# A change to a kernel

A Trainium2 kernel in raw Bass. Each change is traced through the code before it is run; then its result is given, and at the end why.

## The inputs

From the reference program:

~~~python
D_MODEL = 1024
BATCH = 1
SEQ = 512
DEPTH = 1
HEAD_DIM = 64
FOX_HEADS = 4
DIFF_HEADS = 4
DIL_HEADS = 8
FOX_W = FOX_HEADS * HEAD_DIM
DIFF_W = DIFF_HEADS * HEAD_DIM
DIL_W = DIL_HEADS * HEAD_DIM
MIX_W = FOX_W + DIFF_W + DIL_W
DIFF_QK_DIM = HEAD_DIM // 2
IN_COLS = 3 * MIX_W + FOX_HEADS
Q_BLOCK = 128
DIL_CONFIGS = ((128, 1), (512, 4), (2048, 16))
MEM_TOKENS = 256
MEM_HEADS = 4
MEM_HEAD_DIM = D_MODEL // MEM_HEADS
D_FF = 2816
CONV_WIDTH = 3
ALPHA = (2 * DEPTH) ** 0.25
BETA = (8 * DEPTH) ** -0.25
LN_EPS = 1e-5
NEG_INF = -1e30
FORGET_BIAS_INIT = 3.0
kernel_name = 'hybrid_fox_diff_dilated_postnorm_decoder'
_drawn_inputs = setup_inputs
def setup_inputs(seed: int = 0) -> dict:
    key = jax.random.key(seed)
    ks = jax.random.split(key, 24)
    f32 = jnp.float32
    nrm = lambda k, shape, scale: jax.random.normal(k, shape, f32) * scale
    gain = lambda k, shape: 1.0 + 0.02 * jax.random.normal(k, shape, f32)
    return {
        'x': jax.random.normal(ks[0], (BATCH, SEQ, D_MODEL), f32),
        'mem': jax.random.normal(ks[1], (BATCH, MEM_TOKENS, D_MODEL), f32),
        'w_in': nrm(ks[2], (DEPTH, D_MODEL, IN_COLS), D_MODEL ** -0.5),
        'b_f': FORGET_BIAS_INIT + nrm(ks[3], (DEPTH, FOX_HEADS), 0.1),
        'lambda_q1': nrm(ks[4], (DEPTH, DIFF_QK_DIM), 0.1),
        'lambda_k1': nrm(ks[5], (DEPTH, DIFF_QK_DIM), 0.1),
        'lambda_q2': nrm(ks[6], (DEPTH, DIFF_QK_DIM), 0.1),
        'lambda_k2': nrm(ks[7], (DEPTH, DIFF_QK_DIM), 0.1),
        'diff_norm_g': gain(ks[8], (DEPTH, HEAD_DIM)),
        'w_o': nrm(ks[9], (DEPTH, MIX_W, D_MODEL), MIX_W ** -0.5 * BETA),
        'ln1_g': gain(ks[10], (DEPTH, D_MODEL)),
        'ln1_b': nrm(ks[11], (DEPTH, D_MODEL), 0.02),
        'w_mq': nrm(ks[12], (DEPTH, D_MODEL, D_MODEL), D_MODEL ** -0.5),
        'w_mkv': nrm(ks[13], (DEPTH, D_MODEL, 2 * D_MODEL), D_MODEL ** -0.5),
        'w_mo': nrm(ks[14], (DEPTH, D_MODEL, D_MODEL), D_MODEL ** -0.5 * BETA),
        'ln2_g': gain(ks[15], (DEPTH, D_MODEL)),
        'ln2_b': nrm(ks[16], (DEPTH, D_MODEL), 0.02),
        'w_up': nrm(ks[17], (DEPTH, D_MODEL, 2 * D_FF), D_MODEL ** -0.5),
        'conv_w': nrm(ks[18], (DEPTH, CONV_WIDTH, 1, 2 * D_FF), CONV_WIDTH ** -0.5),
        'conv_b': nrm(ks[19], (DEPTH, 2 * D_FF), 0.02),
        'w_down': nrm(ks[20], (DEPTH, D_FF, D_MODEL), D_FF ** -0.5 * BETA),
        'ln3_g': gain(ks[21], (DEPTH, D_MODEL)),
        'ln3_b': nrm(ks[22], (DEPTH, D_MODEL), 0.02),
    }
def setup_inputs(seed=0):
    import zlib
    import numpy as np
    out = dict(_drawn_inputs(seed))
    spreads = {}
    factors = {'b_f': 64.0,
     'lambda_q1': 5.396,
     'lambda_k1': 6.806,
     'lambda_q2': 8.0,
     'lambda_k2': 8.0,
     'diff_norm_g': 23.374,
     'ln1_g': 2.785,
     'ln1_b': 2.704,
     'ln2_g': 2.726,
     'ln2_b': 2.734,
     'conv_b': 6.616,
     'ln3_g': 7.534,
     'ln3_b': 7.754}
    for name, (base, spread) in spreads.items():
        noise = np.random.default_rng([zlib.crc32(name.encode()), seed]).standard_normal(out[name].shape)
        drawn = base * np.exp(spread * noise) if base else spread * noise
        out[name] = __import__('jax').numpy.asarray(drawn.astype(out[name].dtype))
    for name, factor in factors.items():
        out[name] = (out[name] * factor).astype(out[name].dtype)
    return out
~~~

## The kernel

This version passes the check below. Parts that the changes do not touch are left out, as marked.

~~~python
from contextlib import ExitStack
import numpy as np
import concourse.bass as bass
from concourse import mybir
F32 = mybir.dt.float32
F32R = mybir.dt.float32r
I32 = mybir.dt.int32
ALU = mybir.AluOpType
ACT = mybir.ActivationFunctionType
AX = mybir.AxisListType
P = 128
SEQ = 512
D = 1024
MEM = 256
HD = 64
FOX, DIFF, DIL = 4, 4, 8
FOX_W, DIFF_W, DIL_W = FOX * HD, DIFF * HD, DIL * HD
HEADS = FOX + DIFF + DIL
D_FF = 2816
MEM_HEADS = 4
TT = SEQ // P
KT = D // P
MT = MEM // P
FT = D_FF // P
UNIT = 2048
VEC_PART = 1536
HALF = 512
ALPHA = 2.0 ** 0.25
LN_EPS = 1e-5
NEG = -1e30
BIG = 3e38
LAM_INIT = 0.2
N_SLOPES = DIFF + DIL
SLOPES = [float(np.float32(2.0 ** (-8.0 * j / N_SLOPES))) for j in range(1, N_SLOPES + 1)]
DIFF_SLOPES = SLOPES[::N_SLOPES // DIFF]
DIL_SLOPES = [s for j, s in enumerate(SLOPES) if j % (N_SLOPES // DIFF)]
PHASES = [("v", "tm", 4, 4), ("qk", "fm", 8, 2), ("mv", "tm", 4, 2), ("wo", "tm", 4, 4),
# ... lines 38 to 44 left out
N_UNITS = _u
SHARED = [UNIT0["v"], UNIT0["v"] + 1, UNIT0["mk"] + 2, UNIT0["mk"] + 3]
DOWN_KT = [4, 4, 4, 4, 3, 3]
DOWN_K0 = [0, 4, 8, 12, 16, 19]
def chunks_through(phase, n):
    return CHUNK0[phase] + CHUNKS[phase] * n
HEAD_ORDER = [FOX + h for h in range(DIFF)] + list(range(FOX)) + list(range(FOX + DIFF, HEADS))
STEPS = [(hp, i) for hp in range(HEADS) for i in range(TT)]
N_STEPS = len(STEPS)
def is_diff(hp):
    return hp < DIFF
def is_fox(hp):
    return DIFF <= hp < DIFF + FOX
def maps_of(s):
    return [2 * s, 2 * s + 1] if is_diff(STEPS[s][0]) else [DIFF * TT + s]
N_MAPS = maps_of(N_STEPS - 1)[-1] + 1
def bias_item(s):
    hp, i = STEPS[s]
    if is_diff(hp):
        return hp
    if is_fox(hp):
        return DIFF + (hp - DIFF) * TT + i
    return DIFF + FOX * TT + hp - DIFF - FOX
N_ITEMS = bias_item(N_STEPS - 1) + 1
LAST_MAP_OF_ITEM = [max(maps_of(s)[-1] for s in range(N_STEPS) if bias_item(s) == n) for n in range(N_ITEMS)]
HEAD_BLOCKS = TT * (TT + 1) // 2
def prob_place(m):
    s = next(t for t in range(N_STEPS) if m in maps_of(t))
    hp, i = STEPS[s]
    slot = maps_of(s).index(m) if is_diff(hp) else (hp - DIFF) % 2
    before = s - TT if is_diff(hp) or hp == DIFF else s - 2 * TT
    return (slot * HEAD_BLOCKS + i * (i + 1) // 2) * P, before
FILL = 3
FILL_STARTS = [0, 9, 38, 47]
FILL_STEPS = 3 * KT // FILL
AHEAD = 2
PAIR_LAG = 10
TURN_OF_STEP, TURN_OF_PAIR = {}, {}
# ... lines 83 to 86 left out
STEP_OF_TURN = {t: s for s, t in TURN_OF_STEP.items()}
PAIR_OF_TURN = {t: p for p, t in TURN_OF_PAIR.items()}
S_BANKS = [4, 5, 0]
FILL_BANK = 1
T_BANKS = [6, 7]
O_BANKS = [2, 3]
X_S_BANKS = [4, 5, 2, 3]
X_AHEAD = 2
def qk_place(hp, j):
    head = HEAD_ORDER[hp]
    if is_diff(hp):
        h = head - FOX
        return 4 + h // 2, 6 + h // 2, (h % 2) * HD + j * HD // 2, HD // 2
    if is_fox(hp):
        return head // 2, 2 + head // 2, (head % 2) * HD, HD
    g = head - FOX - DIFF
    tile = 8 + 4 * (g // 4) + (g % 4) // 2
    return tile, tile + 2, (g % 2) * HD, HD
def build_layer(nc, x, mem, w_in, b_f, lq1, lk1, lq2, lk2, diff_g, w_o, ln1_g, ln1_b, w_mq, w_mkv,
# ... lines 106 to 109 left out
    def sb(name, shape, dt=F32, stack=ctx):
        return stack.enter_context(nc.sbuf_tensor(name, shape, dt))
    def sem(name):
        return ctx.enter_context(nc.semaphore(name))
    with ctx:
        x_tok = sb("x_tok", [P, TT, D])
        act_hi = sb("act_hi", [P, KT, SEQ], F32R)
        act_lo = sb("act_lo", [P, KT, SEQ], F32R)
# ... lines 118 to 168 left out
        ps = ctx.enter_context(nc.psum_tensor("ps", [P, 8, HALF], F32))
        mem_tok = scratch[:, :, :].rearrange("p a b -> p (a b)").rearrange("p (m d) -> p m d", m=MT)
        side_rows = side[:, :, :].rearrange("p a b -> p (a b)").rearrange("p (r f) -> p r f", f=P)
        lam_in = side_rows[:, 8, :].rearrange("p (r d) -> p r d", r=4)
        side_gain = side[:, :, :].rearrange("p a b -> p (a b)").rearrange("p (m d) -> p m d", m=2)
        def rms_t(p):
            return qk_t[:, 4 + p, :]
# ... lines 176 to 215 left out
        mq_evac = sem("mq_evac")
        mem_turned = sem("mem_turned")
        mem_hi_done = sem("mem_hi_done")
        mem_lo_done = sem("mem_lo_done")
        mk_turned = sem("mk_turned")
        mk_ready = sem("mk_ready")
        qk_done = sem("qk_done")
        scored = sem("scored")
        exp_done = sem("exp_done")
        mixed = sem("mixed")
        turned = sem("turned")
        prob_t_ready = sem("prob_t_ready")
        pv_done = sem("pv_done")
        normed = sem("normed")
        squared = sem("squared")
        rms_summed = sem("rms_summed")
        rms_scaled = sem("rms_scaled")
        o_rmsed = sem("o_rmsed")
        o_hi_done = sem("o_hi_done")
        o_lo_done = sem("o_lo_done")
        res_done = [sem(f"res_done{n}") for n in range(3)]
        var_ready = [sem(f"var_ready{n}") for n in range(3)]
        rstd_ready = [sem(f"rstd_ready{n}") for n in range(3)]
        z_ready = [sem(f"z_ready{n}") for n in range(2)]
        z_turned = [sem(f"z_turned{n}") for n in range(2)]
        y_by_act = [sem(f"y_by_act{n}") for n in range(2)]
        y_by_vec = [sem(f"y_by_vec{n}") for n in range(2)]
        z_hi_done = [sem(f"z_hi_done{n}") for n in range(2)]
        z_lo_done = [sem(f"z_lo_done{n}") for n in range(2)]
        ln_applied = [sem(f"ln_applied{n}") for n in range(3)]
        neg_mean_ready = sem("neg_mean_ready")
        last_z_ready = sem("last_z_ready")
        last_gained = sem("last_gained")
        last_half_gained = sem("last_half_gained")
        last_half_done = sem("last_half_done")
        xs_done = sem("xs_done")
        x_maxed = sem("x_maxed")
        x_exp_done = sem("x_exp_done")
        x_scaled = sem("x_scaled")
        xp_turned = sem("xp_turned")
        xp_t_ready = sem("xp_t_ready")
        xo_done = sem("xo_done")
        xo_hi_done = sem("xo_hi_done")
        xo_lo_done = sem("xo_lo_done")
        tap2_done = sem("tap2_done")
        tap1_done = sem("tap1_done")
        conv_done = sem("conv_done")
        gelu_done = sem("gelu_done")
        gated = sem("gated")
        gate_hi_done = sem("gate_hi_done")
        gate_lo_done = sem("gate_lo_done")
        mask_step = sem("mask_step")
        count_ready = sem("count_ready")
        count_ln = sem("count_ln")
        dil_mask_made = sem("dil_mask_made")
        lam_summed = sem("lam_summed")
        eps_set = sem("eps_set")
        vec_step = sem("vec_step")
        act_step = sem("act_step")
        def fm_src(w, c0, n):
            return w[0].rearrange("(k p) c -> p k c", p=P)[:, :, bass.ds(c0, n)]
        def tm_src(w, k0, nk, c0, n):
            return w[0].rearrange("(k p) c -> p k c", p=P)[:, k0:k0 + nk, bass.ds(c0, n)]
        def fm_slot(t, s):
            return t[:, s, :].rearrange("p (k c) -> p k c", k=KT)
        def tm_slot(t, s, nk=4):
            return t[:, s, 0:nk * HALF].rearrange("p (k c) -> p k c", k=nk)
        doubled = [UNIT0["v"], UNIT0["v"] + 1]
        def loaded_value(u):
            return 16 * (u // 2 + 1 + sum(1 for d in doubled if d % 2 == u % 2 and d <= u))
        FQ, FK, FV, FF = 0, FOX_W, 2 * FOX_W, 3 * FOX_W
        DQ = FF + FOX
        DK, DV = DQ + DIFF_W, DQ + 2 * DIFF_W
        CQ = DQ + 3 * DIFF_W
        CK, CV = CQ + DIL_W, CQ + 2 * DIL_W
        block = ctx.enter_context(nc.Block())
        @block.sync
        def _(sp):
            def load(u, dst, src):
                if u >= 2:
                    sp.wait_ge(split_done, u - 1)
                if u - 2 in SHARED:
                    sp.wait_ge(vec_split, SHARED.index(u - 2) + 1)
                sp.dma_start(dst, src).then_inc(raw_loaded[u % 2], 16)
            def load_tm_halves(phase, w, c0):
                for h in range(2):
                    for k in range(2):
                        load(UNIT0[phase] + 2 * h + k, tm_slot(raw, k), tm_src(w, 4 * k, 4, c0 + HALF * h, HALF))
            sp.dma_start(x_tok[:, 0, :], x[0, 0:P, :]).then_inc(x_loaded[0], 16)
            for k in range(2):
                load(UNIT0["v"] + k, tm_slot(raw, k)[:, :, 0:FOX_W], tm_src(w_in, 4 * k, 4, FV, FOX_W))
                sp.dma_start(tm_slot(raw, k)[:, :, FOX_W:HALF],
                             tm_src(w_in, 4 * k, 4, DV, DIFF_W)).then_inc(raw_loaded[k], 16)
                for t in range(1, TT if k == 0 else 1):
                    sp.dma_start(x_tok[:, t, :], x[0, t * P:(t + 1) * P, :]).then_inc(x_loaded[t], 16)
            for k in range(2):
                load(UNIT0["v"] + 2 + k, tm_slot(raw, k), tm_src(w_in, 4 * k, 4, CV, HALF))
# ... lines 313 to 316 left out
            sp.wait_ge(scored, N_MAPS)
            sp.dma_start(side_gain[:, 0, :], ln1_g.to_broadcast([P, D])).then_inc(gains_loaded[0], 16)
            sp.dma_start(side_gain[:, 1, :], ln1_b.to_broadcast([P, D])).then_inc(gains_loaded[0], 16)
            load_tm_halves("mk", w_mkv, 0)
            for n in range(4):
                load(UNIT0["mq"] + n, fm_slot(raw, n % 2), fm_src(w_mq, 256 * n, 256))
            sp.wait_ge(ln_applied[0], TT)
            sp.dma_start(side_gain[:, 0, :], ln2_g.to_broadcast([P, D])).then_inc(gains_loaded[1], 16)
            sp.dma_start(side_gain[:, 1, :], ln2_b.to_broadcast([P, D])).then_inc(gains_loaded[1], 16)
            load_tm_halves("mo", w_mo, 0)
            u0 = UNIT0["up"]
# ... lines 328 to 337 left out
            sp.wait_ge(gate_lo_done, 2 + FT)
            sp.dma_start(side_gain[:, 0, :], ln3_g.to_broadcast([P, D])).then_inc(gains_loaded[2], 16)
            sp.dma_start(side_gain[:, 1, :], ln3_b.to_broadcast([P, D])).then_inc(gains_loaded[2], 16)
            for t in range(TT - 1):
                sp.wait_ge(ln_applied[2], t + 1)
                sp.dma_start(out[0, t * P:(t + 1) * P, :], x_tok[:, t, :]).then_inc(stored, 16)
            for h in range(2):
                sp.wait_ge(last_half_done, h + 1)
                sp.dma_start(out[0, (TT - 1) * P:, HALF * h:HALF * (h + 1)],
                             x_tok[:, TT - 1, HALF * h:HALF * (h + 1)]).then_inc(stored, 16)
            sp.wait_ge(stored, 16 * (TT + 1))
        @block.gpsimd
        def _(pool):
# ... lines 351 to 364 left out
            def split(u, s, free_chunks):
                c0 = VEC_PART if u in SHARED else 0
                pool.wait_ge(raw_loaded[s], loaded_value(u))
                if free_chunks is not None:
                    pool.wait_ge(dense_done, free_chunks)
                pool.tensor_scalar(w_hi[:, s, c0:], raw[:, s, c0:], 1.0, 0.0, ALU.mult, ALU.add).then_inc(hi_split, 1)
                pool.wait_ge(hi_split, u + 1)
                pool.tensor_tensor(w_lo[:, s, c0:], raw[:, s, c0:], w_hi[:, s, c0:].bitcast(F32),
                                   ALU.subtract).then_inc(split_done, 1)
# ... lines 374 to 377 left out
            def split_units(first, last):
                for u in range(first, last):
                    split(u, u % 2, chunks_to[u - 1] if u >= 2 else None)
            split_units(0, UNIT0["mv"] + 2)
            def make_bias(n):
# ... lines 383 to 388 left out
                if DIFF <= n < DIFF + FOX * TT:
# ... lines 390 to 394 left out
                    pool.tensor_scalar(slot[:, 0:w], causal[:, SEQ - w:SEQ], forget_q[:, i, h:h + 1], 1.0,
                                       ALU.add, ALU.mult).then_inc(bias_scaled, 1)
                    pool.wait_ge(bias_scaled, n + 1)
                    pool.tensor_tensor(slot[:, 0:w], slot[:, 0:w], scratch[:, h, 0:w],
                                       ALU.subtract).then_inc(bias_made, 1)
                    return
                if n < DIFF:
                    slope, mask = DIFF_SLOPES[n], causal
                    pool.wait_ge(masks_made, 4)
                else:
                    slope, mask = DIL_SLOPES[n - DIFF - FOX * TT], dil_mask
                    pool.wait_ge(dil_mask_made, 1)
                pool.tensor_scalar(slot, dist[:, :], -slope, 1.0, ALU.mult, ALU.mult).then_inc(bias_scaled, 1)
                pool.wait_ge(bias_scaled, n + 1)
                pool.tensor_tensor(slot, slot, mask[:, :], ALU.add).then_inc(bias_made, 1)
            for n in range(N_ITEMS):
                make_bias(n)
                if n in (DIFF + FOX * TT, DIFF + FOX * TT + 1):
                    u = UNIT0["mv"] + 2 + n - DIFF - FOX * TT
                    split_units(u, u + 1)
            split_units(UNIT0["wo"], UNIT0["up"])
            rounded = pool.alloc_register("rounded")
            u0 = UNIT0["up"]
            pool.reg_mov(rounded, u0)
            with pool.Fori(0, FT // 2) as t:
                for s in range(2):
                    u = u0 + s
                    pool.wait_ge(raw_loaded[s], 16 * t + loaded_value(u))
                    pool.wait_ge(dense_done, 4 * t + (chunks_to[u0] + 2 * (s - 1)))
                    pool.reg_add(rounded, rounded, 1)
                    pool.tensor_scalar(w_hi[:, s, :], raw[:, s, :], 1.0, 0.0, ALU.mult, ALU.add).then_inc(hi_split, 1)
                    pool.wait_ge(hi_split, rounded)
                    pool.tensor_tensor(w_lo[:, s, :], raw[:, s, :], w_hi[:, s, :].bitcast(F32),
                                       ALU.subtract).then_inc(split_done, 1)
            u0 = UNIT0["down"]
            with pool.Fori(0, 2) as h:
                for n in range(6):
                    u, s, w = u0 + n, n % 2, DOWN_KT[n] * HALF
                    pool.wait_ge(raw_loaded[s], 48 * h + loaded_value(u))
                    pool.wait_ge(dense_done, chunks_to[u - 1])
                    pool.wait_ge(dense_done, 24 * h + (chunks_to[u0] + 4 * (n - 1)))
                    pool.reg_add(rounded, rounded, 1)
                    pool.tensor_scalar(w_hi[:, s, 0:w], raw[:, s, 0:w], 1.0, 0.0, ALU.mult,
                                       ALU.add).then_inc(hi_split, 1)
                    pool.wait_ge(hi_split, rounded)
                    pool.tensor_tensor(w_lo[:, s, 0:w], raw[:, s, 0:w], w_hi[:, s, 0:w].bitcast(F32),
                                       ALU.subtract).then_inc(split_done, 1)
            pool.wait_ge(gains_loaded[2], 32)
            for t in range(TT - 1):
                pool.wait_ge(last_gained, t + 1)
                pool.tensor_tensor(x_tok[:, t, :], x_tok[:, t, :], side_gain[:, 1, :], ALU.add)\
                    .then_inc(ln_applied[2], 1)
        @block.tensor
        def _(pe):
            def fm_unit(s, done_value, bank, bank_free, operand_ready=None):
                pe.wait_ge(split_done, done_value)
                for q in range(2):
                    bank_free(q)
                    for k in range(KT):
                        if operand_ready and q == 0:
                            operand_ready(k)
                        for n, (w, a) in enumerate([(w_hi, act_hi), (w_hi, act_lo), (w_lo, act_hi)]):
                            mm = pe.matmul(ps[:, bank + q, :], fm_slot(w, s)[:, k, q * P:(q + 1) * P],
                                           a[:, k, :], start=(k == 0 and n == 0),
                                           stop=(k == KT - 1 and n == 2))
                    mm.then_inc(dense_done, 1)
            def tm_unit(s, done_value, a_hi, a_lo, k0, nk, first, last, bank_free, tiles, bank=0):
                pe.wait_ge(split_done, done_value)
                for t in range(tiles):
                    if first:
                        bank_free(t)
                    for k in range(nk):
                        for n, (w, a) in enumerate([(w_hi, a_hi), (w_hi, a_lo), (w_lo, a_hi)]):
                            out_bank = ps[:, bass.ds(bank + t, 1), :].rearrange("p a b -> p (a b)")
                            mm = pe.matmul(out_bank, a[:, k0 + k, t * P:(t + 1) * P], tm_slot(w, s, nk)[:, k, :],
                                           start=(first and k == 0 and n == 0),
                                           stop=(last and k == nk - 1 and n == 2))
                    mm.then_inc(dense_done, 1)
            def tm_phase(phase, evac, a_hi=act_hi, a_lo=act_lo, tiles=TT, before_last_tile=lambda: None,
                         before_unit=lambda h, k: None):
                pe.sem_inc(evac, tiles)
                with pe.Fori(0, 2) as h:
                    for k in range(2):
                        def bank_free(t):
                            if t == tiles - 1:
                                before_last_tile()
                            pe.wait_ge(evac, tiles * h + (t + 1))
                        before_unit(h, k)
                        tm_unit(k, 2 * h + (UNIT0[phase] + k + 1), a_hi, a_lo, 4 * k, 4, k == 0, k == 1,
                                bank_free, tiles)
            def fm_phase(phase, evac, pairs, operand_ready=None):
                pe.sem_inc(evac, 4)
                def pair(t, ready=None):
                    for s in range(2):
                        fm_unit(s, 2 * t + (UNIT0[phase] + s + 1), 2 * s,
                                lambda q, s=s: pe.wait_ge(evac, 4 * t + (2 * s + q + 1)),
                                ready if s == 0 else None)
                if operand_ready:
                    pair(0, operand_ready)
                with pe.Fori(1 if operand_ready else 0, pairs) as t:
                    pair(t)
            def turn_x(t):
                pe.wait_ge(x_loaded[t], 16)
                for n in (2 * t, 2 * t + 1):
                    if n >= 4:
                        pe.wait_ge(x_lo_done, n - 3)
                    for k in range(4):
                        kt = 4 * (n % 2) + k
                        mm = pe.transpose(ps[:, 4 + n % 4, k * P:(k + 1) * P], x_tok[:, t, kt * P:(kt + 1) * P],
                                          ident[:, :])
                    mm.then_inc(x_turned, 1)
# ... lines 506 to 508 left out
            def x_tile_ready(t):
                if t + 1 < TT:
                    turn_x(t + 1)
                pe.wait_ge(x_lo_done, 2 * t + 1)
# ... lines 513 to 532 left out
            for r in range(8):
                n = 2 * FT if r < 4 else KT
                mm = pe.transpose(ps[:, 6, r * 2 * FT:r * 2 * FT + n], side_rows[0:n, r, :], ident[0:n, 0:n])
            mm.then_inc(rows_turned, 1)
# ... lines 537 to 552 left out
            def scores(s):
                hp, i = STEPS[s]
                for j, m in enumerate(maps_of(s)):
                    if m < 2:
                        pe.wait_ge(forget_k_ready, m + 1)
                    if m >= len(S_BANKS):
                        pe.wait_ge(scored, m - len(S_BANKS) + 1)
                    tq, tk, r, d = qk_place(hp, j)
                    pe.matmul(ps[:, S_BANKS[m % len(S_BANKS)], 0:(i + 1) * P], qk_t[r:r + d, tq, i * P:(i + 1) * P],
                              qk_t[r:r + d, tk, 0:(i + 1) * P], start=True, stop=True).then_inc(qk_done, 1)
            def turn_bank_free(turn):
                last = turn - 2
                if last in STEP_OF_TURN:
                    pe.wait_ge(prob_t_ready, STEP_OF_TURN[last] + 1)
                elif last in PAIR_OF_TURN:
                    pe.wait_ge(rms_scaled, 2 * PAIR_OF_TURN[last] + 1)
            def turn_probs(s):
                hp, i = STEPS[s]
                turn = TURN_OF_STEP[s]
                turn_bank_free(turn)
                if turn < 2:
                    pe.wait_ge(forget_k_ready, turn + 3)
                pe.wait_ge(normed, s + 1)
                c, _ = prob_place(maps_of(s)[0])
                for b in range(i + 1):
                    mm = pe.transpose(ps[:, T_BANKS[turn % 2], b * P:(b + 1) * P],
                                      prob[:, c + b * P:c + (b + 1) * P], ident[:, :])
                mm.then_inc(turned, 1)
            def weigh_values(s):
                hp, i = STEPS[s]
                head = HEAD_ORDER[hp]
                pe.wait_ge(prob_t_ready, s + 1)
                if i == 0 and hp % 2 == 0 and hp >= 4:
                    pe.wait_ge(o_lo_done, hp // 2 - 1)
                r = (hp % 2) * HD
                for b in range(i + 1):
                    mm = pe.matmul(ps[r:r + HD, O_BANKS[hp // 2 % 2], i * P:(i + 1) * P],
                                   v_tok[:, b, head * HD:(head + 1) * HD], prob_t[:, s % 2, b * P:(b + 1) * P],
                                   start=(b == 0), stop=(b == i))
                mm.then_inc(pv_done, 1)
            def sum_squares(p):
                turn = TURN_OF_PAIR[p]
                turn_bank_free(turn)
                pe.wait_ge(ones_made, 3)
                pe.wait_ge(squared, p + 1)
                pe.matmul(ps[:, T_BANKS[turn % 2], :], head_ones[:, :], rms_t(p), start=True,
                          stop=True).then_inc(rms_summed, 1)
            def fill(k):
                for n, first in enumerate(FILL_STARTS):
# ... lines 602 to 612 left out
                    if k == first + FILL_STEPS - 1:
                        mm.then_inc(mv_half, 1) if t == 0 else mm.then_inc(dense_done, 2 * CHUNKS["mv"])
            for s in range(AHEAD + 1):
                scores(s)
# ... lines 617 to 626 left out
            def turn_z(n, k):
                if k >= 4:
                    pe.wait_ge([y_by_act, y_by_vec][k % 2][n], k // 2 - 1)
                for t in range(TT):
                    mm = pe.transpose(ps[:, 4 + k % 4, t * P:(t + 1) * P], x_tok[:, t, k * P:(k + 1) * P],
                                      ident[:, :])
                mm.then_inc(z_turned[n], 1)
            def turn_first_z(n):
                for t in range(TT):
                    pe.wait_ge(z_ready[n], t + 1)
                    for k in range(4):
                        mm = pe.transpose(ps[:, 4 + k, t * P:(t + 1) * P], x_tok[:, t, k * P:(k + 1) * P],
                                          ident[:, :])
                        if t == TT - 1:
                            mm.then_inc(z_turned[n], 1)
            def normed_ready(n, k):
                if 1 <= k < KT - 3:
                    turn_z(n, k + 3)
                pe.wait_ge(z_lo_done[n], k + 1)
# ... lines 646 to 652 left out
            def query_operand(k):
                normed_ready(0, k)
                if k < KT - 1:
                    return
                for n in range(4):
                    for f in range(2):
                        for m in range(MT):
                            c = (2 * n + f) * P
                            mm = pe.transpose(ps[:, 4 + n, (2 * f + m) * P:(2 * f + m + 1) * P],
                                              mem_k[:, m, c:c + P], ident[:, :])
                    mm.then_inc(mk_turned, 1)
# ... lines 664 to 677 left out
            def x_turn(c):
                if c % 2 == 0 and c >= 4:
                    pe.wait_ge(xp_t_ready, c // 2 - 1)
                pe.wait_ge(x_scaled, c + 1)
                for m in range(MT):
                    mm = pe.transpose(ps[:, 6 + (c // 2) % 2, ((c % 2) * MT + m) * P:((c % 2) * MT + m + 1) * P],
                                      xp[:, c % 4, m * P:(m + 1) * P], ident[:, :])
                mm.then_inc(xp_turned, 1)
            def x_weigh(h):
                pe.wait_ge(xp_t_ready, 2 * h + 2)
                for f in range(2):
                    if h >= 1:
                        pe.wait_ge(xo_lo_done, 2 * (h - 1) + f + 1)
                    for m in range(MT):
                        c = (2 * h + f) * P
                        mm = pe.matmul(ps[:, f, :], mem_v[:, m, c:c + P], xp_t[:, h % 2, m, :],
                                       start=(m == 0), stop=(m == MT - 1))
                    mm.then_inc(xo_done, 1)
            N_X = MEM_HEADS * TT
# ... lines 697 to 717 left out
        def _(act):
            steps = [0]
            def chain(ins):
                steps[0] += 1
                ins.then_inc(act_step, 1)
                act.wait_ge(act_step, steps[0])
# ... lines 724 to 774 left out
            def exps(s):
                hp, i = STEPS[s]
                for j, m in enumerate(maps_of(s)):
                    act.wait_ge(scored, m + 1)
                    c, _ = prob_place(m)
                    row = prob[:, c:c + (i + 1) * P]
                    act.activation(row, row, ACT.Exp, bias=neg_max[:, m:m + 1], scale=-1.0,
                                   accum_out=den[:, j, s:s + 1]).then_inc(exp_done, 1)
            def keep_probs(s):
                hp, i = STEPS[s]
                turn = TURN_OF_STEP[s]
                act.wait_ge(turned, s + 1)
                if s >= 2:
                    act.wait_ge(pv_done, s - 1)
                w = (i + 1) * P
                act.activation(prob_t[:, s % 2, 0:w], ps[:, T_BANKS[turn % 2], 0:w], ACT.Copy).then_inc(prob_t_ready, 1)
            def square(p):
                act.wait_ge(pv_done, 8 * (p + 1))
                act.activation(rms_t(p), ps[:, O_BANKS[p % 2], :], ACT.Square).then_inc(squared, 1)
            def find_rms(p):
                act.wait_ge(rms_summed, p + 1)
                act.wait_ge(eps_set, 1)
                act.activation(rms_t(p), ps[:, T_BANKS[TURN_OF_PAIR[p] % 2], :], ACT.Ln, scale=1.0 / HD,
                               bias=eps[:, :]).then_inc(rms_scaled, 1)
                act.wait_ge(rms_scaled, 2 * p + 1)
                act.activation(rms_t(p), rms_t(p), ACT.Exp, scale=-0.5).then_inc(rms_scaled, 1)
            def output_high(p):
                if is_diff(2 * p):
                    act.wait_ge(o_rmsed, p + 1)
                    src = rms_t(p)
                else:
                    act.wait_ge(pv_done, 8 * (p + 1))
                    src = ps[:, O_BANKS[p % 2], :]
                act.activation(act_hi[:, HEAD_ORDER[2 * p] // 2, :], src, ACT.Copy).then_inc(o_hi_done, 1)
# ... lines 809 to 833 left out
            def ln_rstd(n):
                for t in range(TT):
                    act.wait_ge(var_ready[n], t + 1)
                    chain(act.activation(ln_var[:, t:t + 1], mean_var[:, t, 1:2], ACT.Ln, bias=eps[:, :]))
                    act.activation(rstd[:, t:t + 1], ln_var[:, t:t + 1], ACT.Exp, scale=-0.5).then_inc(rstd_ready[n], 1)
            def ln_high(n):
                def apply(k):
                    act.wait_ge(z_turned[n], k + 1)
                    if k >= 4:
                        act.wait_ge(z_lo_done[n], k - 3)
                    act.activation(scratch[:, k % 4, :], ps[:, 4 + k % 4, :], ACT.Identity,
                                   scale=ln_cols[:, 2 * n, k:k + 1], bias=ln_cols[:, 2 * n + 1, k:k + 1])\
                       .then_inc(y_by_act[n], 1)
# ... lines 847 to 866 left out
            N_X = MEM_HEADS * TT
            def x_exp(c):
                act.wait_ge(x_maxed, c + 1)
                if c >= 4:
                    act.wait_ge(xp_turned, c - 3)
                act.activation(xp[:, c % 4, :], ps[:, X_S_BANKS[c % 4], 0:MEM], ACT.Exp, bias=x_neg_max[:, c:c + 1],
                               accum_out=x_den[:, c:c + 1]).then_inc(x_exp_done, 1)
            def x_keep(pair):
                h, i = pair // 2, 2 * (pair % 2)
                act.wait_ge(xp_turned, 2 * pair + 2)
                if h >= 2:
                    act.wait_ge(xo_done, 2 * (h - 1))
                for t in range(2):
                    ins = act.activation(xp_t[:, h % 2, :, (i + t) * P:(i + t + 1) * P],
                                         ps[:, 6 + pair % 2, t * MT * P:(t + 1) * MT * P]
                                         .rearrange("p (m q) -> p m q", m=MT), ACT.Copy)
                ins.then_inc(xp_t_ready, 1)
            def xo_high(h):
                for f in range(2):
                    act.wait_ge(xo_done, 2 * h + f + 1)
                    act.activation(act_hi[:, 2 * h + f, :], ps[:, f, :], ACT.Copy).then_inc(xo_hi_done, 1)
# ... lines 888 to 902 left out
                def tap2(q, tile0):
                    act.wait_ge(dense_done, 4 * t + (CHUNK0["up"] + q + 1))
                    if q < 2:
                        act.wait_ge(gelu_done, 2 * t + (q + 1))
                    else:
                        act.wait_ge(gated, 2 * t + (q - 1))
                    act.wait_ge(cols_ready, 2)
                    act.activation(scratch[:, q, :], ps[:, q, :], ACT.Identity,
                                   scale=conv_cols[:, 2, bass.ds(2 * t + tile0, 1)],
                                   bias=conv_cols[:, 3, bass.ds(2 * t + tile0, 1)]).then_inc(tap2_done, 1)
# ... lines 913 to 926 left out
            for t in range(TT):
# ... lines 928 to 936 left out
                act.activation(x_tok[:, t, :], x_tok[:, t, :], ACT.Identity, scale=rstd[:, t:t + 1],
                               bias=ln_shift[:, t:t + 1]).then_inc(last_z_ready, 1)
        @block.vector
        def _(vec):
            steps = [0]
            def chain(ins):
                steps[0] += 1
                ins.then_inc(vec_step, 1)
                vec.wait_ge(vec_step, steps[0])
            def sub_hi(dst, src, hi):
                return vec.tensor_tensor(dst, src, hi.bitcast(F32), ALU.subtract)
# ... lines 948 to 955 left out
            def split_part(n, free_chunks=None):
                u, cols = SHARED[n], slice(0, VEC_PART)
                hi, lo, src = w_hi[:, u % 2, cols], w_lo[:, u % 2, cols], raw[:, u % 2, cols]
                vec.wait_ge(raw_loaded[u % 2], loaded_value(u))
                if free_chunks is not None:
                    vec.wait_ge(dense_done, free_chunks)
                vec.tensor_copy(hi, src).then_inc(vec_rounded, 1)
                vec.wait_ge(vec_rounded, n + 1)
                sub_hi(lo, src, hi).then_inc(vec_split, 1)
# ... lines 965 to 973 left out
            def mask_chain(ins):
                masks[0] += 1
                ins.then_inc(mask_step, 1)
                vec.wait_ge(mask_step, masks[0])
# ... lines 978 to 991 left out
            for n in range(2):
                vec.tensor_tensor_reduce(lam_in[:, 2 * n, :], lam_in[:, 2 * n, :], lam_in[:, 2 * n + 1, :], 1.0, 0.0,
                                         ALU.mult, ALU.add, lam_s[:, n:n + 1]).then_inc(lam_summed, 1)
            vec.wait_ge(ff_summed, 1)
            vec.wait_ge(dil_mask_made, 1)
            vec.tensor_scalar(fg[:, 0, :], ps[0:FOX, 4, :], bf_col[:, :], None, ALU.add).then_inc(gate_chain, 1)
            vec.wait_ge(gate_chain, 3)
            vec.scalar_tensor_tensor(fg[:, 1, :], fg[:, 0, :], -1.0, fg[:, 0, :], ALU.mult, ALU.max)\
               .then_inc(gate_chain, 1)
            vec.wait_ge(gate_exp, 2)
# ... lines 1002 to 1008 left out
            chain(vec.tensor_scalar(lam_s[:, 5:6], lam_s[:, 4:5], -LAM_INIT, None, ALU.add))
            chain(vec.tensor_scalar(diff_gain[:, :], diff_gain[:, :], 1.0 - LAM_INIT, None, ALU.mult))
            vec.memset(eps[:, :], LN_EPS).then_inc(eps_set, 1)
            vec.wait_ge(forget_turned, 1)
# ... lines 1013 to 1020 left out
            def score(s):
                hp, i = STEPS[s]
                n = bias_item(s)
                w = (i + 1) * P
                lo = 0 if is_fox(hp) else SEQ - w
                vec.wait_ge(bias_made, n + 1)
                for m in maps_of(s):
                    vec.wait_ge(qk_done, m + 1)
                    c, before = prob_place(m)
                    if before < 0:
                        vec.wait_ge(forget_spread, FOX)
                    else:
                        vec.wait_ge(turned, before + 1)
                    vec.tensor_tensor_reduce(prob[:, c:c + w], ps[:, S_BANKS[m % len(S_BANKS)], 0:w],
                                             side[:, n % 4, lo:lo + w], -1.0, BIG, ALU.add, ALU.min,
                                             neg_max[:, m:m + 1]).then_inc(scored, 1)
            def mix(s):
                hp, i = STEPS[s]
                m0, m1 = maps_of(s)
                w = (i + 1) * P
                vec.wait_ge(exp_done, m1 + 1)
                chain(vec.reciprocal(mix_s[:, 0, s:s + 1], den[:, 1, s:s + 1]))
                chain(vec.scalar_tensor_tensor(mix_s[:, 1, s:s + 1], den[:, 0, s:s + 1], mix_s[:, 0, s:s + 1],
                                               lam_s[:, 5:6], ALU.mult, ALU.mult))
                c0, c1 = prob_place(m0)[0], prob_place(m1)[0]
                vec.scalar_tensor_tensor(prob[:, c0:c0 + w], prob[:, c1:c1 + w], mix_s[:, 1, s:s + 1],
                                         prob[:, c0:c0 + w], ALU.mult, ALU.add).then_inc(mixed, 1)
            def norm(s):
                hp, i = STEPS[s]
                c, _ = prob_place(maps_of(s)[0])
                row = prob[:, c:c + (i + 1) * P]
                vec.wait_ge(mixed, s + 1) if is_diff(hp) else vec.wait_ge(exp_done, maps_of(s)[0] + 1)
                chain(vec.reciprocal(den[:, 0, s:s + 1], den[:, 0, s:s + 1]))
                vec.tensor_scalar(row, row, den[:, 0, s:s + 1], None, ALU.mult).then_inc(normed, 1)
            def scale_pair(p):
                vec.wait_ge(rms_scaled, 2 * p + 2)
                vec.scalar_tensor_tensor(rms_t(p), ps[:, O_BANKS[p % 2], :], diff_gain[:, :], rms_t(p),
                                         ALU.mult, ALU.mult).then_inc(o_rmsed, 1)
            def output_low(p):
                src = rms_t(p) if is_diff(2 * p) else ps[:, O_BANKS[p % 2], :]
                kt = HEAD_ORDER[2 * p] // 2
                vec.wait_ge(o_hi_done, p + 1)
                sub_hi(act_lo[:, kt, :], src, act_hi[:, kt, :]).then_inc(o_lo_done, 1)
# ... lines 1064 to 1079 left out
            def add_residual(n, phase, units, h, t, bank=0):
                x_half = x_tok[:, t, HALF * h:HALF * (h + 1)]
                vec.wait_ge(dense_done, chunks_through(phase, units * h + units - 1) + t + 1)
                vec.scalar_tensor_tensor(x_half, x_half, ALPHA, ps[:, bank + t, :], ALU.mult, ALU.add).then_inc(res_done[n], 1)
                credits = TT if n < 2 else 0
                vec.wait_ge(res_done[n], credits + TT * h + t + 1)
                chain(vec.bn_stats(stats[:, t, h, :], x_half))
            def find_var(n, t):
                vec.bn_aggr(mean_var[:, t, :], stats[:, t, :, :].rearrange("p a b -> p (a b)")).then_inc(var_ready[n], 1)
            def layer_norm(n, phase):
                for t in range(TT):
                    add_residual(n, phase, 2, 0, t)
                def normalise(t):
                    vec.wait_ge(rstd_ready[n], t + 1)
                    vec.tensor_scalar(x_tok[:, t, :], x_tok[:, t, :], mean_var[:, t, 0:1], rstd[:, t:t + 1],
                                      ALU.subtract, ALU.mult).then_inc(z_ready[n], 1)
                for t in range(TT):
                    add_residual(n, phase, 2, 1, t)
                    find_var(n, t)
                    if t >= 1:
                        normalise(t - 1)
# ... lines 1101 to 1104 left out
                def apply(k):
                    vec.wait_ge(z_turned[n], k + 1)
                    if k >= 4:
                        vec.wait_ge(z_lo_done[n], k - 3)
                    vec.tensor_scalar(scratch[:, k % 4, :], ps[:, 4 + k % 4, :], ln_cols[:, 2 * n, k:k + 1],
                                      ln_cols[:, 2 * n + 1, k:k + 1], ALU.mult, ALU.add).then_inc(y_by_vec[n], 1)
                apply(1)
                for k in range(KT):
# ... lines 1113 to 1117 left out
                for t in range(TT):
                    chain(vec.tensor_tensor(x_tok[:, t, :], x_tok[:, t, :], side_gain[:, 0, :], ALU.mult))
                    vec.tensor_tensor(x_tok[:, t, :], x_tok[:, t, :], side_gain[:, 1, :], ALU.add)\
                       .then_inc(ln_applied[n], 1)
            layer_norm(0, "wo")
            N_X = MEM_HEADS * TT
            def x_max(c):
                vec.wait_ge(xs_done, c + 1)
                vec.tensor_reduce(x_neg_max[:, c:c + 1], ps[:, X_S_BANKS[c % 4], 0:MEM], AX.X, ALU.max,
                                  negate=True).then_inc(x_maxed, 1)
            def x_scale(c):
                vec.wait_ge(x_exp_done, c + 1)
                chain(vec.reciprocal(x_rden[:, c:c + 1], x_den[:, c:c + 1]))
                vec.tensor_scalar(xp[:, c % 4, :], xp[:, c % 4, :], x_rden[:, c:c + 1], None, ALU.mult)\
                   .then_inc(x_scaled, 1)
            for c in range(X_AHEAD):
# ... lines 1134 to 1142 left out
                        vec.wait_ge(xo_hi_done, 2 * h + f + 1)
                        sub_hi(act_lo[:, 2 * h + f, :], ps[:, f, :], act_hi[:, 2 * h + f, :])\
                           .then_inc(xo_lo_done, 1)
            layer_norm(1, "mo")
            vec.wait_ge(ln_applied[1], TT)
            vec.sem_inc(gate_lo_done, 2)
            with vec.Fori(0, FT // 2) as t:
                def older_taps(q, tile0):
                    vec.wait_ge(tap2_done, 4 * t + (q + 1))
                    vec.scalar_tensor_tensor(scratch[:, q, 1:SEQ], ps[:, q, 0:SEQ - 1],
                                             conv_cols[:, 1, bass.ds(2 * t + tile0, 1)], scratch[:, q, 1:SEQ],
                                             ALU.mult, ALU.add).then_inc(tap1_done, 1)
                    vec.wait_ge(tap1_done, 4 * t + (q + 1))
                    vec.scalar_tensor_tensor(scratch[:, q, 2:SEQ], ps[:, q, 0:SEQ - 2],
                                             conv_cols[:, 0, bass.ds(2 * t + tile0, 1)], scratch[:, q, 2:SEQ],
                                             ALU.mult, ALU.add).then_inc(conv_done, 1)
                for q, tile0 in enumerate([0, 1, FT, FT + 1]):
                    older_taps(q, tile0)
                for q in range(2):
                    vec.wait_ge(gelu_done, 2 * t + (2 + q + 1))
                    vec.wait_ge(conv_done, 4 * t + (4 + q + 3))
                    vec.wait_ge(gate_lo_done, 2 * t + (q + 1))
                    vec.tensor_tensor(side[:, 2 + q, :], side[:, q, :], scratch[:, 2 + q, :], ALU.mult)\
                       .then_inc(gated, 1)
                for q in range(2):
                    vec.wait_ge(gate_hi_done, 2 * t + (q + 1))
                    tile = bass.ds(2 * t + q, 1)
                    vec.tensor_tensor(gate_lo[:, tile, :].rearrange("p a b -> p (a b)"), side[:, 2 + q, :],
                                      gate_hi[:, tile, :].rearrange("p a b -> p (a b)").bitcast(F32),
                                      ALU.subtract).then_inc(gate_lo_done, 1)
            for t in range(TT):
                add_residual(2, "down", 6, 0, t, 4)
            vec.wait_ge(gains_loaded[2], 32)
            def apply_gain(t):
                vec.wait_ge(last_z_ready, t + 1)
                vec.tensor_tensor(x_tok[:, t, :], x_tok[:, t, :], side_gain[:, 0, :], ALU.mult).then_inc(last_gained, 1)
            for t in range(TT):
                add_residual(2, "down", 6, 1, t)
                if t == TT - 1:
                    apply_gain(t - 1)
                find_var(2, t)
                vec.wait_ge(var_ready[2], t + 1)
                if t < TT - 1:
                    vec.tensor_scalar(neg_mean[:, t:t + 1], mean_var[:, t, 0:1], -1.0, None, ALU.mult)\
                       .then_inc(neg_mean_ready, 1)
                    if t >= 1:
                        apply_gain(t - 1)
            last = x_tok[:, TT - 1, :]
            for h in range(2):
                cols = slice(HALF * h, HALF * (h + 1))
                vec.scalar_tensor_tensor(last[:, cols], last[:, cols], mean_var[:, TT - 1, 0:1],
                                         side_gain[:, 0, cols], ALU.subtract, ALU.mult).then_inc(last_half_gained, 1)
            vec.wait_ge(rstd_ready[2], 1)
            for h in range(2):
                cols = slice(HALF * h, HALF * (h + 1))
                vec.wait_ge(last_half_gained, h + 1)
                vec.scalar_tensor_tensor(last[:, cols], last[:, cols], rstd[:, TT - 1:TT], side_gain[:, 1, cols],
                                         ALU.mult, ALU.add).then_inc(last_half_done, 1)
_INS = ["x", "mem", "w_in", "b_f", "lambda_q1", "lambda_k1", "lambda_q2", "lambda_k2", "diff_norm_g", "w_o",
        "ln1_g", "ln1_b", "w_mq", "w_mkv", "w_mo", "ln2_g", "ln2_b", "w_up", "conv_w", "conv_b", "w_down",
        "ln3_g", "ln3_b"]
_OUTS = [((1, SEQ, D), "float32")]
def kernel(**inputs):
    import numpy as _np
    import concourse.bacc as _bacc
    from concourse import mybir as _mybir
    from concourse.bass_utils import run_bass_kernel_spmd as _run
    nc = _bacc.Bacc("TRN2", target_bir_lowering=False, num_devices=1)
    arrays, args = {}, []
    for name in _INS:
        a = _np.ascontiguousarray(inputs[name])
        arrays[f"in_{name}_dram"] = a
        args.append(nc.dram_tensor(f"in_{name}_dram", a.shape, _mybir.dt.from_np(a.dtype), kind="ExternalInput").ap())
    for i, (shape, dtype) in enumerate(_OUTS):
        dt = _mybir.dt.from_np(_np.dtype(dtype))
        args.append(nc.dram_tensor(f"out_{i}_dram", shape, dt, kind="ExternalOutput").ap())
    build_layer(nc, *args)
    r = _run(nc, [arrays], core_ids=[0])
    return r.results[0]["out_0_dram"]
~~~

## The check

Each version is built for the chip and then run in the instruction-level simulator with its race detector on. The run must end, and the outputs must be finite and agree with the reference within bounds. A version can fail by a data race, a semaphore race, a deadlock, NaN or inf, wrong values, a read of memory that it has not written, or a refusal by the build. The simulator fills memory that was never written with NaN and refuses most reads of bytes that still belong to an earlier tile.

## Change 1, to the kernel above

~~~diff
--- before.py
+++ after.py
@@ -441,6 +441,10 @@
                                        ALU.subtract).then_inc(split_done, 1)
             pool.wait_ge(gains_loaded[2], 32)
             for t in range(TT - 1):
+                if t < TT - 2:
+                    pool.wait_ge(last_z_ready, t + 1)
+                    pool.tensor_tensor(x_tok[:, t, :], x_tok[:, t, :], side_gain[:, 0, :], ALU.mult)\
+                        .then_inc(last_gained, 1)
                 pool.wait_ge(last_gained, t + 1)
                 pool.tensor_tensor(x_tok[:, t, :], x_tok[:, t, :], side_gain[:, 1, :], ALU.add)\
                     .then_inc(ln_applied[2], 1)
@@ -1173,20 +1177,17 @@
             for t in range(TT):
                 add_residual(2, "down", 6, 0, t, 4)
             vec.wait_ge(gains_loaded[2], 32)
-            def apply_gain(t):
-                vec.wait_ge(last_z_ready, t + 1)
-                vec.tensor_tensor(x_tok[:, t, :], x_tok[:, t, :], side_gain[:, 0, :], ALU.mult).then_inc(last_gained, 1)
             for t in range(TT):
                 add_residual(2, "down", 6, 1, t)
                 if t == TT - 1:
-                    apply_gain(t - 1)
+                    vec.wait_ge(last_z_ready, t)
+                    vec.tensor_tensor(x_tok[:, t - 1, :], x_tok[:, t - 1, :], side_gain[:, 0, :], ALU.mult)\
+                       .then_inc(last_gained, 1)
                 find_var(2, t)
                 vec.wait_ge(var_ready[2], t + 1)
                 if t < TT - 1:
                     vec.tensor_scalar(neg_mean[:, t:t + 1], mean_var[:, t, 0:1], -1.0, None, ALU.mult)\
                        .then_inc(neg_mean_ready, 1)
-                    if t >= 1:
-                        apply_gain(t - 1)
             last = x_tok[:, TT - 1, :]
             for h in range(2):
                 cols = slice(HALF * h, HALF * (h + 1))
~~~

### Trace

1. The hunks, in order.
   - Hunk 1 (Pool, final loop over t = 0, 1, 2): for t = 0 and 1 it adds a wait on `last_z_ready` and a Pool `tensor_tensor` multiply of `x_tok[:, t, :]` by `side_gain[:, 0, :]`, which increments `last_gained`.
   - Hunk 2 (Vector, final loop): `apply_gain` is removed. The multiply for tile 2 stays inline at t = 3. The multiplies for tiles 0 and 1, formerly at t = 1 and t = 2, are gone.
   - Buffers touched: `x_tok` tiles 0 to 2 and `side_gain` row 0. Semaphores touched: `last_gained`, `last_z_ready`, `ln_applied[2]`. No allocation changes.

2. Increments of `last_gained` before the change: Vector `apply_gain(0)` at t = 1, `apply_gain(1)` at t = 2, `apply_gain(2)` at t = 3. All three came from one engine, in order. Pool's waits were 1, 2, 3.
   After the change: Pool multiply 0 and Pool multiply 1 each add 1, and Vector's multiply of tile 2 adds 1. The total is still 3, now from two engines.

3. Can Vector's increment arrive before one of Pool's, so that a wait is met by the wrong increment? Pool's order is: wait `last_z_ready` >= 1, mul 0, wait `last_gained` >= 1, add 0, wait `last_z_ready` >= 2, mul 1, wait `last_gained` >= 2, add 1, then wait `last_gained` >= 3, add 2.
   Vector's increment needs `vec.wait_ge(last_z_ready, t)` with t = 3, so `last_z_ready` >= 3, and then its own multiply. Nothing in that chain waits on `last_gained`, on `ln_applied[2]` or on any other Pool result.

4. The question is then whether something else orders Pool's multiplies before Vector's. `last_z_ready` is incremented by Scalar: `act.activation(x_tok[:, t, :], x_tok[:, t, :], ACT.Identity, scale=rstd..., bias=ln_shift...)`. The lines just before it, 928 to 936, are left out. They belong to the Scalar loop over t and would read `var_ready[2]`, `neg_mean_ready` and form `rstd` and `ln_shift`.
   The base code contains no Pool increment in this region other than `ln_applied[2]`, whose printed waiter here is `sp.wait_ge(ln_applied[2], t + 1)`. Scalar's path in the base kernel had no reason to wait on Pool, and the diff does not touch Scalar.

5. Trace the counts on a slow-Pool schedule. Scalar finishes z0, z1, z2, so `last_z_ready` = 3. Vector passes its wait at t = 3 after `add_residual(2, "down", 6, 1, 3)` and multiplies tile 2. If Pool is still in mul 0, Vector makes `last_gained` = 1. Pool's `pool.wait_ge(last_gained, 1)` then passes while mul 0 may not have landed, and add 0 reads `x_tok[:, 0, :]` written by mul 0.
   The same holds for `pool.wait_ge(last_gained, 2)`: mul 0 plus Vector's increment satisfy it without mul 1.

6. Does Pool's own order protect add 0 from mul 0? Both use 128 partitions over the same columns, so each core reads only what it wrote. The Trainium skill's GPSIMD page says that completion gates only what waits on the semaphore and does not hold back the next Pool instruction; its hazard is reading another core's partitions, which is not the case here. That may keep the silicon values right, but the wait itself can still be met by different increments, which is a fault in its own right for the check. The other Pool chains of this kernel, such as `hit_split` in `split`, spelled `pool.wait_ge(hi_split, u + 1)`, always wait on a semaphore that only Pool advances.

7. Correction to step 6: the semaphore's name there is `hi_split`; the point is unchanged.

8. Is the timing overlap realistic? Scalar's z for tile t follows `neg_mean_ready` for tile t. The last residual for tile 3 comes after `dense_done` for that tile: six units of accumulation feed bank 3, and the last unit finishes tiles 0, 1, 2, 3 in turn with three or four k steps times three matmuls each, so tiles arrive spaced by a dozen matmuls.
   A Pool `tensor_tensor` over 1024 fp32 elements at about 2.6 cycles per element takes about 2.2 microseconds, and Pool has mul 0, add 0, mul 1 before its second increment, about 6.7 microseconds after `last_z_ready` = 1. Vector's increment comes after tile 3's residual, two tiles of spacing plus small work later. An interleaving in which Vector increments between Pool's first and second is plausible by the numbers. An order check does not depend on it in any case, since nothing orders the increments.

9. The last wait, `pool.wait_ge(last_gained, 3)`, needs all three increments, so add 2 is properly ordered after Vector's mul 2. Only waits 1 and 2 are ambiguous.

10. Could the accesses race elsewhere? `side_gain[:, 0, :]` is read by Pool after `pool.wait_ge(gains_loaded[2], 32)`, which covers both DMAs of 16, and by Vector after its own wait of 32. These reads of `side_gain` by two engines do not conflict. `x_tok` tile 0 is written by Scalar and then by Pool after `last_z_ready` >= 1; tile 1 after >= 2. Tile 2 is written by Vector after >= 3. The `last` tile is 3 and stays with Vector. The store waits on `ln_applied[2]` >= t + 1, incremented only by Pool in order. These close.

11. Deadlock? Pool's wait on `last_z_ready` depends on Scalar and Vector's `neg_mean_ready`, neither of which the printed lines show waiting on `last_gained`. No cycle appears. Legality: all-fp32 SBUF multiply on Pool with no PSUM operand; the same instruction form with ADD already runs there. Values: the same mul then add in fp32, so unchanged on an orderly schedule.

12. Neighbours of the removed Vector code: at t = 1 and t = 2 `apply_gain` also carried `vec.wait_ge(last_z_ready, t)`. Vector's later instructions at those trips touch `x_tok` tiles t + 1 and the `neg_mean` columns, not tiles 0 or 1, so no ordering for those tiles is lost by the removal.

13. Weighing: data accesses, shapes, legality and progress close. What remains is `last_gained`, now advanced by Pool and Vector without order between Vector's increment and Pool's waits for 1 and 2. That is a property of the program on every schedule, and the forecast is that the race detector reports it as a semaphore race at one of those waits.

Verdict before the run: it fails with a semaphore race (chance of passing: 6 in 100).

### Result

The version failed with a semaphore race.

~~~text
SemaphoreRace: DVE (I-5323) increments semaphore 190:last_gained from 2 to 3 and is not ordered after Pool (I-630)'s wait for it >= 1, which can be met by Pool (I-628) (incremented it to 1) and also by this update: on hardware the wait may pass after either.
~~~

## Trying a fix

Step 5 found this fault. DVE I-5323, the tile 2 multiply, took `last_gained` from 2 to 3; Pool I-630 waits for 1, which I-628, multiply 0, supplied here. Pool's multiplies need a semaphore of their own, which leaves Vector independent of Pool.

~~~diff
--- before.py
+++ after.py
@@ -247,4 +247,5 @@
         last_z_ready = sem("last_z_ready")
         last_gained = sem("last_gained")
+        pool_gained = sem("pool_gained")
         last_half_gained = sem("last_half_gained")
         last_half_done = sem("last_half_done")
@@ -445,6 +446,8 @@
                     pool.wait_ge(last_z_ready, t + 1)
                     pool.tensor_tensor(x_tok[:, t, :], x_tok[:, t, :], side_gain[:, 0, :], ALU.mult)\
-                        .then_inc(last_gained, 1)
-                pool.wait_ge(last_gained, t + 1)
+                        .then_inc(pool_gained, 1)
+                    pool.wait_ge(pool_gained, t + 1)
+                else:
+                    pool.wait_ge(last_gained, 1)
                 pool.tensor_tensor(x_tok[:, t, :], x_tok[:, t, :], side_gain[:, 1, :], ALU.add)\
                     .then_inc(ln_applied[2], 1)
~~~

Pool's multiplies raise `pool_gained` to 1 and 2, each waited for before the matching add. Vector alone raises `last_gained`, once, and Pool waits for 1 before add 2, so neither count mixes engines. The new risks are one more semaphore, likely number 217 of 256 if numbering follows the declarations, and an ordering through left-out Scalar lines that the removed Vector waits supplied. Both look small, and no wait cycle is added. Chance of passing: 93 in 100.

The patched version passed the check.

The run confirms that a separate `pool_gained` cures the fault; not run on a chip. Pool still multiplies tiles 0 and 1, and Vector gains no wait, so no part or overlap is given up. The forecast's "likely number 217" for the new semaphore is wrong: declared right after 190, `last_gained`, it would be 191, and `act_step` 217. Its risk in "left-out Scalar lines" was a guess, and no race showed.

## Why change 1 failed

A wait on a count is sound if each increment that it did not count is ordered after the wait, or after the increments that it counted. The rule is settled from the checker's source. Before the change all three increments came from Vector's `apply_gain`, in order, so a later one could not stand in for an earlier one.

Harm on a chip is unclear. The multiply and the add cover the same partitions from the same start, and the Trainium skill's GPSIMD page says that a core starts the next instruction after its own share of the last; its stale-read warning concerns a different core's writes.

The trace in hindsight. The forecast was right. Steps 3 and 5 decided it: Vector's increment waits on `last_z_ready` and on neither Pool multiply, so it can meet Pool's wait for 1.

Step 6 is false in the name `hit_split`; the semaphore is `hi_split`, as its own quoted wait shows, and step 7 corrects the name rightly. Step 8 is false in "three or four k steps": the last unit has `DOWN_KT` 3, so each tile gets 3 × 3 = 9 matmuls, not "a dozen". Step 3 is too broad in "any other Pool result": Vector's residuals wait on `dense_done`, whose matmuls wait on Pool's `split_done`, but those splits precede Pool's multiplies and order nothing here.

Step 4 rested on the left-out lines 928 to 936, and the result supports its reading: no order through Scalar was found. Step 8's interleaving was a guess; in the reported run Vector's increment came after both Pool multiplies. Step 6's silicon doubt stays open. The patched version passed with steps 10 and 11 bearing on the same data accesses, so no second fault lay behind the first.

To carry over. When part of a chain of counted increments of 1 moves to another engine, check every wait on that semaphore below the full count: if any increment that the wait is not meant to count, on whichever engine, is ordered neither after that wait nor after the increments it counted, it can meet the wait in place of the intended one.
